# A change to a kernel

A Trainium2 kernel in Tile for eight cores. Each change is traced through the code before it is run; then its result is given, and at the end why.

## The inputs

From the reference program:

~~~python
D_MODEL = 1024
BATCH = 1
SEQ = 1024
DEPTH = 2
CHUNK = 64
Q_BLOCK = 128
HEAD_DIM = 64
ROPE_THETA = 10000.0
EPS = 1e-6
N_HEADS_TOTAL = D_MODEL // HEAD_DIM
SB_HEADS = N_HEADS_TOTAL // 4
SB_WIDTH = SB_HEADS * HEAD_DIM
SW_HEADS = N_HEADS_TOTAL // 2
SW_KV_HEADS = SW_HEADS // 4
SW_WINDOW = 128
SW_WINDOW_CHUNKS = SW_WINDOW // CHUNK
SW_WIDTH = SW_HEADS * HEAD_DIM
ML_HEADS = N_HEADS_TOTAL // 4
ML_NOPE = HEAD_DIM
ML_ROPE = HEAD_DIM // 2
ML_V = HEAD_DIM
ML_Q_RANK = D_MODEL // 4
ML_KV_RANK = D_MODEL // 8
ML_WIDTH = ML_HEADS * ML_V
MIX_WIDTH = SB_WIDTH + SW_WIDTH + ML_WIDTH
D_FF = 4 * D_MODEL
IN_SB = 3 * SB_WIDTH
IN_SW = SW_WIDTH + 2 * SW_KV_HEADS * HEAD_DIM
IN_ML = ML_Q_RANK + ML_KV_RANK + ML_ROPE
IN_WIDTH = IN_SB + IN_SW + IN_ML
kernel_name = "hybrid_stickbreak_swa_mla_block"
_drawn_inputs = setup_float32
def setup_float32(seed: int = 0) -> dict:
    key = jax.random.key(0)
    ks = jax.random.split(key, 16)
    def nrm(k, shape, scale):
        return jax.random.normal(k, shape, jnp.float32) * scale
    def gain(k, shape):
        return 1.0 + 0.02 * jax.random.normal(k, shape, jnp.float32)
    return {
        "x": nrm(ks[0], (BATCH, SEQ, D_MODEL), 1.0),
        "attn_norm": gain(ks[1], (DEPTH, D_MODEL)),
        "w_in": nrm(ks[2], (DEPTH, D_MODEL, IN_WIDTH), D_MODEL ** -0.5),
        "mla_q_norm": gain(ks[3], (DEPTH, ML_Q_RANK)),
        "mla_kv_norm": gain(ks[4], (DEPTH, ML_KV_RANK)),
        "w_mla_uq": nrm(ks[5], (DEPTH, ML_Q_RANK, ML_HEADS * (ML_NOPE + ML_ROPE)), ML_Q_RANK ** -0.5),
        "w_mla_ukv": nrm(ks[6], (DEPTH, ML_KV_RANK, ML_HEADS * (ML_NOPE + ML_V)), ML_KV_RANK ** -0.5),
        "sink_logits": nrm(ks[7], (DEPTH, SW_HEADS), 0.5),
        "group_norm": gain(ks[8], (DEPTH, MIX_WIDTH)),
        "w_out": nrm(ks[9], (DEPTH, MIX_WIDTH, D_MODEL), MIX_WIDTH ** -0.5),
        "mlp_norm": gain(ks[10], (DEPTH, D_MODEL)),
        "w_mlp_in": nrm(ks[11], (DEPTH, D_MODEL, D_FF), D_MODEL ** -0.5),
        "w_mlp_out": nrm(ks[12], (DEPTH, D_FF, D_MODEL), D_FF ** -0.5),
        "final_norm": gain(ks[13], (D_MODEL,)),
    }
def setup_float32(seed=0):
    import zlib
    import numpy as np
    out = dict(_drawn_inputs(seed))
    spreads = {}
    factors = {'mla_q_norm': 8.0,
     'mla_kv_norm': 4.655,
     'sink_logits': 8.0,
     'group_norm': 3.171,
     'mlp_norm': 3.036,
     'final_norm': 2.711}
    for name, (base, spread) in spreads.items():
        noise = np.random.default_rng([zlib.crc32(name.encode()), seed]).standard_normal(out[name].shape)
        drawn = base * np.exp(spread * noise) if base else spread * noise
        out[name] = __import__('jax').numpy.asarray(drawn.astype(out[name].dtype))
    for name, factor in factors.items():
        out[name] = (out[name] * factor).astype(out[name].dtype)
    return out
def setup_inputs():
    return {k: jnp.asarray(v).astype(jnp.bfloat16) for k, v in setup_float32(0).items()}
~~~

## The kernel

This version passes the check below. Parts that the changes do not touch are left out, as marked.

~~~python
import numpy as np
import ml_dtypes
import concourse.bass as bass
from concourse import mybir
BF = mybir.dt.bfloat16
F32 = mybir.dt.float32
HF = mybir.dt.float16
AF = mybir.ActivationFunctionType
OP = mybir.AluOpType
AX = mybir.AxisListType
EPS = 1e-6
ALL = ("core_a", "core_b", "hbm")
GROUPS = [list(range(8))]
NEG = -30000.0
L = 2
# ... lines 16 to 22 left out
def _const_tables():
# ... lines 24 to 27 left out
    ones = np.ones((128, 128))
# ... lines 29 to 40 left out
    common = np.concatenate([ident, negtri, negones, ones, ones / 128, ones / 256, ones / 512, ones / 1024, perm128, permml], axis=1)
    half = []
    for h in range(2):
# ... lines 44 to 47 left out
        kc = np.arange(256)[None, :] // 64
        lim = np.where(row < 64, h, 2 + h)
        ml = np.where(kc <= lim, 0.0, NEG)
        half.append(np.concatenate([sb, ml], axis=1))
    half = np.stack(half).reshape(256, 320)
# ... lines 53 to 60 left out
    cml = np.concatenate([np.ones((64, 1024)), c, c, np.zeros((32, 1024))])
    sml = np.concatenate([np.zeros((64, 1024)), s, s, np.zeros((32, 1024))])
    rope = np.stack([csw, ssw, cml, sml], axis=1)
    rope = rope.reshape(128, 4, 8, 128).transpose(2, 0, 1, 3).reshape(8 * 128, 512)
    return common, half, rope
def kernel(tc, ins, outs):
    nc = tc.nc
    bf = ml_dtypes.bfloat16
    common_np, half_np, rope_np = _const_tables()
# ... lines 70 to 76 stand in the diff
            tc.psum_pool(name="ps", bufs=1) as pp:
        def bank(b, shape=(128, 512), dt=F32, name="bank"):
            return pp.tile(list(shape), dt, tag=f"b{b}", name=name)
# ... lines 80 to 116 stand in the diff
            return i
        SY = mybir.DependencyInfo(mybir.DependencyClass.Sync, mybir.DependencyReason.DATA)
        def load(out, in_, src=None):
            d = nc.sync.dma_start(out=out, in_=in_)
            if src is not None:
                tc.add_manual_dep(d.ins, src.ins.name, SY, reason="prefetch order")
        def alloc_in():
            l = len(Wml)
            Wml.append(wp.tile([128, 8, 416], BF, tag="wml", name=f"wml{l}"))
            Wsb.append(wp.tile([128, 8, 768], BF, tag="wsb", name=f"wsb{l}"))
# ... lines 127 to 163 stand in the diff
        for k in range(8):
            T.transpose(xps[:, k, :], x_tok[:, 128 * k:128 * k + 128], identb[:])
        X = []
        for p, (c, n) in enumerate(PIECES):
            X.append(ap.tile([128, 8, n], F32, tag=f"x{p}", name=f"x{p}"))
            (V.tensor_copy if p % 2 == 0 else S.copy)(X[p][:], xps[:, :, c:c + n])
        gps = bank(0, (128, 64), F32, "gps")
# ... lines 171 to 186 stand in the diff
        def rsqrt_eps(out, ms):
            n = int(np.prod(out.shape[1:]))
            lg = tp.tile([128, 256], F32, tag="lg", name="lg")
            view = lg[:, 0:n]
            if len(out.shape) == 3:
                view = view.rearrange("p (a b) -> p a b", b=128)
            act_exp(view, ms, AF.Ln, bias=epst[:])
            act_exp(out, view, AF.Exp, scale=-0.5)
        def a2a(pairs, stream, pattern="R p S f -> S p R f", rep=None):
# ... lines 196 to 204 left out
        o1024b = cp.tile([128, 128], BF, name="o1024b")
        V.tensor_copy(o1024b[:], o1024)
        def scaled(src, col, n, name):
            t = tp2.tile([128, 8, n], F32, tag="xgn", name=name)
            V.tensor_tensor(t[:], src, gains[:, col:col + 8].unsqueeze(2).to_broadcast([128, 8, n]), OP.mult)
            return t
        def piece_rstd(x, p, n, b, name):
            sq = tp2.tile([128, 8, n], BF, tag="sqp", name="sqp_" + name)
            S.activation(sq[:], x[:], AF.Square)
            ps = bank(b, (128, 128), F32, "ms_" + name)
            for k in range(8):
                T.matmul(ps[:, 0:n], o1024, sq[:, k, :], start=(k == 0), stop=(k == 7))
            rs = tp2.tile([128, 2, n], F32, tag="rs", name="rs_" + name)
            act_exp(rs[:, 0, :], ps[:, 0:n], AF.Ln, bias=epst[:])
            act_exp(rs[:, 1, :], rs[:, 0, :], AF.Exp, scale=-0.5)
            return rs[:, 1, :]
        class Proj:
            def __init__(self, l):
                self.l = l
                self.h = []
                self.s_ml = ap.tile([96, 8, 128], HF, tag="s_ml", name="s_ml")
                self.s_mlq = ap.tile([96, 8, 64], HF, tag="s_mlq", name="s_mlq")
                self.s_vml = ap.tile([128, 8, 64], HF, tag="s_vml", name="s_vml")
                self.s_sb = ap.tile([64, 8, 192], HF, tag="s_sb", name="s_sb")
# ... lines 229 to 234 stand in the diff
                c, n = PIECES[ps[0]][0], sum(PIECES[p][1] for p in ps)
                hT = ap.tile([128, 8, n], HF, tag=f"hT{ps[0]}_{n}", name=f"hT{ps[0]}")
                self.h.append((c, n, hT))
                for p in ps:
                    pc, pn = PIECES[p]
# ... lines 240 to 250 stand in the diff
                for k in range(8):
                    T.matmul(self.lat[64:96, 3, c:c + n], Wml[l][:, k, 384:416], hT[:, k, :], start=(k == 0), stop=(k == 7))
# ... lines 253 to 271 stand in the diff
                S.activation(sql[:], lat[:, 0:3, :], AF.Square)
# ... lines 273 to 282 stand in the diff
                T.matmul(lms[:, 1, :], o128, sql[:, 2, :], start=True, stop=True)
                lr = tp.tile([128, 2, 128], F32, tag="lr", name="lr")
                rsqrt_eps(lr[:], lms[:])
                self.cT = cT = tp.tile([128, 3, 128], HF, tag="cT", name="cT")
                for m, gc, li in ((0, 48 + 2 * l, 0), (1, 49 + 2 * l, 0), (2, 52 + l, 1)):
                    V.scalar_tensor_tensor(cT[:, m, :], lat[:, m, :], gains[:, gc:gc + 1], lr[:, li, :], OP.mult, OP.mult)
            def send_sb(self):
                sbp, sbv = self.sbp, self.sbv
                sview = self.s_sb[:].rearrange("p (t q h) f -> p t q h f", t=2, q=2)
                for par in range(2):
                    r0 = 64 * par
                    S.copy(sview[:, :, par, :, 128:192], sbp[r0:r0 + 64, 0:2, :].rearrange("p t (h f) -> p t h f", h=2))
                    for hh in range(2):
                        V.tensor_copy(sview[:, :, par, hh, 0:128], sbp[r0:r0 + 64, 2:4, :])
                vv = self.s_vsb[:].rearrange("p (j h) f -> p j h f", h=2)
                for hh in range(2):
                    S.copy(vv[:, :, hh, :], sbv[:].rearrange("p (j f) -> p j f", f=64))
                r_sb = ap.tile([64, 8, 192], HF, tag="r_sb", name="r_sb")
                r_vsb = ap.tile([128, 8, 64], HF, tag="r_vsb", name="r_vsb")
                a2a([(r_sb[:], self.s_sb[:]), (r_vsb[:], self.s_vsb[:])], "sb")
                return r_sb, r_vsb
            def up(self):
                l, cT = self.l, self.cT
                qml = bank(3, (128, 4, 128), F32, "qml")
                for j in range(4):
                    for k in range(2):
                        T.matmul(qml[0:96, j, :], Wuq[l][:, k, 96 * j:96 * j + 96], cT[:, k, :], start=(k == 0), stop=(k == 1))
                kml = bank(4, (128, 4, 128), F32, "kml")
                for j in range(4):
                    T.matmul(kml[0:64, j, :], Wukv[l][:, 128 * j:128 * j + 64], cT[:, 2, :], start=True, stop=True)
                vml = bank(5, (128, 256), F32, "vml")
                T.matmul(vml[:].rearrange("p (j f) -> p j f", f=64), cT[:, 2, :], Wukv[l][:].rearrange("p (j f) -> p j f", f=128)[:, :, 64:128], start=True, stop=True)
                self.qml, self.kml, self.vml = qml, kml, vml
            def send_ml(self):
# ... lines 317 to 336 left out
                r_ml = ap.tile([96, 8, 128], HF, tag="r_ml", name="r_ml")
                r_mlq = ap.tile([96, 8, 64], HF, tag="r_mlq", name="r_mlq")
                r_vml = ap.tile([128, 8, 64], HF, tag="r_vml", name="r_vml")
                a2a([(r_ml[:], s_ml[:]), (r_mlq[:], s_mlq[:]), (r_vml[:], s_vml[:])], "ml")
                return r_ml, r_mlq, r_vml
            def send_sw(self):
                swq, swkv, s_sw, s_vsw = self.swq, self.swkv, self.s_sw, self.s_vsw
                wa = tp.tile([128, 5, 128], HF, tag="wa", name="wa")
                wb = tp.tile([128, 5, 128], HF, tag="wb", name="wb")
                for dst, ti in ((wa, 0), (wb, 1)):
                    V.tensor_tensor(dst[:, 0:4, :], swq[:], rope[:, ti:ti + 1, :].to_broadcast([128, 4, 128]), OP.mult)
                for dst, ti in ((wa, 0), (wb, 1)):
                    V.tensor_tensor(dst[:, 4, :], swkv[:, 0, :], rope[:, ti, :], OP.mult)
                wview = s_sw[:].rearrange("p (t q) f -> p t q f", q=2)
                for g in range(2):
                    S.copy(s_vsw[:, 4 * g:4 * g + 4, :], swkv[:, 1, 64 * g:64 * g + 64].unsqueeze(1).to_broadcast([128, 4, 64]))
                qrots = [bank(b, (128, 4, 128), F32, "qrot") for b in (7, 6)]
                krot = bank(0, (128, 2, 128), F32, "krot")
                for par in range(2):
# ... lines 356 to 358 left out
                    S.copy(wview[:, :, par, 0:128], qrots[par][0:64])
                for par in range(2):
                    c0 = 64 * par
                    T.matmul(krot[0:64, par, :], ident[:, c0:c0 + 64], wa[:, 4, :], start=True, stop=False)
                    T.matmul(krot[0:64, par, :], perm128[:, c0:c0 + 64], wb[:, 4, :], start=False, stop=True)
                for g in range(2):
                    V.tensor_copy(s_sw[:, 4 * g:4 * g + 4, 128:256], krot[0:64, g:g + 1, :].to_broadcast([64, 4, 128]))
                r_sw = ap.tile([64, 8, 256], HF, tag="r_sw", name="r_sw")
                r_vsw = ap.tile([128, 8, 64], HF, tag="r_vsw", name="r_vsw")
# ... lines 368 to 384 stand in the diff
            zv = [zb[b_][:, o_:o_ + 64 * (8 - kb)] for kb, (b_, o_) in enumerate(offs)]
            for kb in (1, 7, 2, 6, 3, 5, 4, 0):
                z = zv[kb]
                T.matmul(z.rearrange("p (r f) -> p r f", f=64), r_sb[:, kb, 0:128], r_sb[:, kb:8, 128:192], start=(kb < 5), stop=False, skip_group_check=True)
                T.matmul(z[:, 0:64], ident, sbmask, start=False, stop=True, skip_group_check=True)
            spw = ap.tile([128, 2, 8, 512], HF, tag="ys", name="spw")
            sp, wt = spw[:, 0], spw[:, 1]
            sps_i = []
            for kb in (7, 6, 5, 4, 3, 2, 1, 0):
                n = 64 * (8 - kb)
                sps_i.append(S.activation(sp[:, kb, 512 - n:512], zv[kb], AF.Softplus, scale=0.125))
            pre = S.preload_act_table_set("natural_log_exp_and_others")
            for i_ in sps_i:
# ... lines 398 to 406 stand in the diff
            G.tensor_copy(vwin[64:128, 1:8, :], r_vsw[64:128, 0:7, :])
            smx = [tp.tile([128, 4], F32, tag=f"smx{i}", name="smx") for i in range(2)]
            ssum = [tp.tile([128, 3, 4], F32, tag=f"ssum{i}", name="ssum") for i in range(2)]
            sub = [tp.tile([128, 4, 128], F32, tag=f"sub{i}", name="sub") for i in range(2)]
            pwn = [tp.tile([128, 4, 128], HF, tag=f"pwn{i}", name="pwn") for i in range(2)]
            ptw = [tp.tile([128, 4, 128], HF, tag=f"ptw{i}", name="ptw") for i in range(2)]
            o_sw = ap.tile([64, 8, 128], HF, tag="o_sw", name="o_sw")
            def sw_scores(i):
                swb = bank(6 + i, (128, 4, 128), F32, f"sw{i}")
                for r in range(4 * i, 4 * i + 4):
                    sc = swb[:, r % 4, :]
                    T.matmul(sc[64:128, :], r_sw[:, r, 64:128], r_sw[:, r, 128:256], start=True, stop=True, skip_group_check=True)
                    T.matmul(sc[0:64, 0:64], r_sw[:, r, 0:64], r_sw[:, r, 128:192], start=True, stop=True, skip_group_check=True)
                    if r > 0:
                        T.matmul(sc[0:64, 64:128], r_sw[:, r, 0:64], r_sw[:, r - 1, 192:256], start=True, stop=True, skip_group_check=True)
                    else:
                        V.memset(sc[0:64, 64:128], NEG)
                V.reduce_max(smx[i][:], swb[:], axis=AX.X)
                V.tensor_scalar(smx[i][:], smx[i][:], sink8[:, l:l + 1], None, OP.max)
                V.tensor_tensor(sub[i][:], swb[:], smx[i][:].unsqueeze(2).to_broadcast([128, 4, 128]), OP.subtract)
            def sw_exp(i):
                act_exp(sub[i][:], sub[i][:], AF.Exp, scale=0.125)
                act_exp(ssum[i][:, 1], smx[i][:], AF.Exp, bias=sinkb[:, l:l + 1], scale=-0.125)
                V.reduce_sum(ssum[i][:, 0], sub[i][:], axis=AX.X)
                V.tensor_tensor(ssum[i][:, 0], ssum[i][:, 0], ssum[i][:, 1], OP.add)
                V.reciprocal(ssum[i][:, 2], ssum[i][:, 0])
                V.tensor_tensor(pwn[i][:], sub[i][:], ssum[i][:, 2].unsqueeze(2).to_broadcast([128, 4, 128]), OP.mult)
            def sw_out(i):
                twb = bank(6 + i, (128, 4, 128), HF, "twb")
# ... lines 436 to 438 left out
                osw = bank(6 + i, (128, 4, 128), F32, f"osw{i}")
                for r in range(4 * i, 4 * i + 4):
                    oc = osw[0:64, r % 4, :]
                    T.matmul(oc[:, 64:128], r_vsw[:, r, :], ptw[i][:, r % 4, 64:128], start=True, stop=True, skip_group_check=True)
                    T.matmul(oc[:, 0:64], vwin[:, r, :], ptw[i][:, r % 4, 0:64], start=True, stop=True, skip_group_check=True)
                S.copy(o_sw[:, 4 * i:4 * i + 4, :], osw[0:64])
            pt = ap.tile([128, 8, 512], HF, tag="hm", name="pt")
            msc = 96.0 ** -0.5
            SBANK = ((5,), (3,), (2, 1), (0, 4))
            def ml_scores(i):
                ncol = 256 * (i + 1)
                halves = [(c, min(512, ncol - c)) for c in range(0, ncol, 512)]
                sbk = [bank(b, name=f"s{i}") for b in SBANK[i]]
                mx = tp2.tile([128, 4], F32, tag="mx", name="mx")
                for hi, (c, n) in enumerate(halves):
                    last = c + n == ncol
                    T.matmul(sbk[hi][:, 0:n].rearrange("p (b f) -> p b f", f=128), r_mlq[:, 2 * i:2 * i + 2, :].rearrange("p r f -> p (r f)"), r_ml[:, c // 128:(c + n) // 128, 0:128], start=True, stop=not last, skip_group_check=True)
                    if last:
                        T.matmul(sbk[hi][:, n - 256:n], ident, mlmask, start=False, stop=True, skip_group_check=True)
                    V.reduce_max(mx[:, hi:hi + 1], sbk[hi][:, 0:n], axis=AX.X)
                if len(halves) == 2:
                    V.tensor_tensor(mx[:, 0:1], mx[:, 0:1], mx[:, 1:2], OP.max)
                V.tensor_scalar(mx[:, 2:3], mx[:, 0:1], -msc, None, OP.mult)
                return ncol, halves, sbk, mx
            def ml_probs(i, st):
                ncol, halves, sbk, mx = st
# ... lines 465 to 471 stand in the diff
                V.tensor_scalar(pe[:, 0:ncol], pe[:, 0:ncol], sm[:, 2:3], None, OP.mult)
                tb = bank(SBANK[i][0], (128, 8, 128), HF, "tb")
                nb = ncol // 128
# ... lines 475 to 480 stand in the diff
                    nn = 64 * (8 - kk)
                    T.matmul(zv[kb][:, n - nn:n], negones, sp[:, kk, 512 - nn:512], start=False, stop=False, skip_group_check=True)
                T.matmul(zv[kb], negtri, sp[:, kb, 512 - n:512], start=False, stop=True, skip_group_check=True)
                return act_exp(wt[:, kb, 512 - n:512], zv[kb], AF.Exp, scale=0.125)
# ... lines 485 to 518 stand in the diff
            sw_out(0)
            osb = bank(4, name="osb")
            for kb in range(8):
# ... lines 522 to 528 stand in the diff
            st1 = ml_scores(1)
            st2 = ml_scores(2)
# ... lines 531 to 543 stand in the diff
                T.matmul(oml[0:64, c:512], r_vml[:, kb, :], pt[:, kb, c:512], start=(kb == 0), stop=(kb == 7), skip_group_check=True)
# ... lines 545 to 551 stand in the diff
            hxa = ap.tile([128, 4, 8, 8, 32], BF, tag="ys", name="hxa")
# ... lines 553 to 567 stand in the diff
            def mlp_norm():
                sq = tp.tile([128, 8, 128], BF, tag="sq", name="sq_mlp")
                for p, (c, n) in enumerate(PIECES):
                    S.activation(sq[:, :, c:c + n], x1[p][:], AF.Square)
                ms2 = bank(5, (128, 128), F32, "ms2")
                for k in range(8):
                    T.matmul(ms2[:], o1024, sq[:, k, :], start=(k == 0), stop=(k == 7))
                lg2 = tp.tile([128, 256], F32, tag="lg", name="lg2")
                act_exp(lg2[:, 0:128], ms2[:], AF.Ln, bias=epst[:])
                act_exp(r2[:], lg2[:, 0:128], AF.Exp, scale=-1.0)
            def mlp_in(p):
                c, n = PIECES[p]
                nt = 8 * n
                hm = ap.tile([128, 4, nt], BF, tag=f"hm{p % 2}", name="hm")
                for m in range(4):
                    hp = bank(m % 2, name="hp")
                    for k in range(8):
# ... lines 585 to 591 stand in the diff
                nt = 8 * n
                ys = ysa[:, p % 2]
                yr = yra[:, p]
                for m2 in range(4):
                    yp = bank(2 + m2 % 2, name="yp")
                    for mm in range(2):
                        m = 2 * m2 + mm
                        for k in range(4):
                            T.matmul(yp[:, mm * nt:mm * nt + nt], W2[l][:, k, 128 * m:128 * m + 128], hm[:, k, :], start=(k == 0), stop=(k == 3))
                    dst = ys[:, :, 2 * m2:2 * m2 + 2, :].rearrange("p r m f -> p m r f")
                    src = yp[:, 0:2 * nt].rearrange("p (m r f) -> p m r f", m=2, f=n)
                    if m2 % 2:
                        V.tensor_copy(dst, src)
                    else:
                        S.copy(dst, src)
                a2a([(yr, ys.rearrange("p r m f -> p r (m f)"))], f"rs{p}")
            def reduce_piece(p):
                c, n = PIECES[p]
                red = bank(4, name="red")
                for r in range(8):
                    T.matmul(red[:, 0:8 * n], identb[:], yra[:, p, r, :], start=(r == 0), stop=(r == 7))
                dl = tp2.tile([128, 8, n], F32, tag="pe", name="dl")
                V.tensor_tensor(dl[:], red[:, 0:8 * n].rearrange("p (m f) -> p m f", f=n), r2[:, c:c + n].unsqueeze(1).to_broadcast([128, 8, n]), OP.mult)
                X[p] = ap.tile([128, 8, n], F32, tag=f"x{p}", name=f"x{p}")
                return V.tensor_tensor(X[p][:], dl[:], x1[p][:], OP.add)
            if l + 1 == L:
                oall = wp.tile([128, 8, 1024], BF, tag="wo", name="oall")
            def final_piece(p):
                c, n = PIECES[p]
                xs = scaled(X[p][:], 56, n, "xf")
                r = piece_rstd(X[p], p, n, 5, "fin")
                oT = ap.tile([128, 8, n], BF, tag=f"oT{p % 2}", name="oT")
                V.tensor_tensor(oT[:], xs[:], r.unsqueeze(1).to_broadcast([128, 8, n]), OP.mult)
                ops = bank(6 + p % 2, (128, 8, 128), BF, "ops")
                for k in range(8):
                    T.transpose(ops[0:n, k, :], oT[:, k, :], identb[:])
                ofin = ap.tile([128, 1024], BF, tag=f"ofin{p % 2}", name="ofin")
                S.copy(ofin[c:c + n, 0:512], ops[0:n, 0:4].rearrange("p k f -> p (k f)"))
                V.tensor_copy(ofin[c:c + n, 512:1024], ops[0:n, 4:8].rearrange("p k f -> p (k f)"))
                a2a([(oall[c:c + n], ofin[c:c + n, :])], f"ag{p}", rep="R p f -> S p R f")
                nc.sync.dma_start(out=outs[0][0].rearrange("(r p) d -> p r d", p=128)[c:c + n], in_=oall[c:c + n])
            last = l + 1 == L
            hm = mlp_in(0)
            mlp_out(0, hm)
            mlp_norm()
            hm = mlp_in(1)
            mlp_out(1, hm)
            hm = mlp_in(2)
# ... lines 640 to 663 stand in the diff
~~~

## The check

Each version is built for the chip and then run in the instruction-level simulator with its race detector on. The run must end, and the outputs must be finite and agree with the reference within bounds. A version can fail by a data race, a semaphore race, a deadlock, NaN or inf, wrong values, a read of memory that it has not written, or a refusal by the build. The simulator fills memory that was never written with NaN and refuses most reads of bytes that still belong to an earlier tile. Tile gives a tile its slot at its first write; tiles of one tag take their slots in the order in which the code first writes them, while other ready work may be reordered; a deadlock over slots is found when the kernel is built.

## Change 1, to the kernel above

~~~diff
--- before.py
+++ after.py
@@ -70,7 +70,6 @@
     common_d = nc.inline_tensor(common_np.astype(np.float16), name="k_common")
     half_d = nc.inline_tensor(half_np.astype(np.float16), name="k_half")
     rope_d = nc.inline_tensor(rope_np.astype(np.float32), name="k_rope")
-    pid = nc.sync.partition_id()
     V, S, T, G = nc.vector, nc.scalar, nc.tensor, nc.gpsimd
     with tc.sbuf_pool(name="const", bufs=1) as cp, tc.sbuf_pool(name="wts", bufs=1) as wp, \
             tc.sbuf_pool(name="act", bufs=1) as ap, tc.sbuf_pool(name="tmp", bufs=1) as tp, tc.sbuf_pool(name="tmp2", bufs=2) as tp2, \
@@ -80,37 +79,36 @@
         x_tok = ap.tile([128, 1024], BF, name="x_tok")
         nc.sync.dma_start(out=x_tok[:], in_=ins["x"][0])
         common = cp.tile([128, 10, 128], HF, name="common")
-        nc.scalar.dma_start(out=common[:], in_=common_d[:, :].rearrange("p (a b) -> p a b", b=128))
+        nc.sync.dma_start(out=common[:], in_=common_d[:, :].rearrange("p (a b) -> p a b", b=128))
         ident = common[:, 0, :]
         negtri, negones = common[:, 1, :], common[:, 2, :]
         ones, o128, o256, o512, o1024 = (common[:, j, :] for j in range(3, 8))
         perm128, permml = common[:, 8, :], common[:, 9, :]
+        exp_set = [S.preload_act_table_set("natural_log_exp_and_others")]
         identb = cp.tile([128, 128], BF, name="identb")
         nc.vector.tensor_copy(identb[:], ident)
         gst = cp.tile([64, 128], BF, name="gst")
         nc.vector.memset(gst[:], 0.0)
-        for l in range(L):
-            nc.scalar.dma_start(out=gst[8 * l:8 * l + 8, :], in_=ins["attn_norm"][l].rearrange("(k p) -> k p", p=128))
-            nc.scalar.dma_start(out=gst[16 + 8 * l:24 + 8 * l, :], in_=ins["mlp_norm"][l].rearrange("(k p) -> k p", p=128))
-            nc.scalar.dma_start(out=gst[32 + 8 * l:40 + 8 * l, :], in_=ins["group_norm"][l].rearrange("(k p) -> k p", p=128))
-            nc.scalar.dma_start(out=gst[48 + 2 * l:50 + 2 * l, :], in_=ins["mla_q_norm"][l].rearrange("(k p) -> k p", p=128))
-            nc.scalar.dma_start(out=gst[52 + l:53 + l, :], in_=ins["mla_kv_norm"][l].rearrange("(k p) -> k p", p=128))
-        nc.scalar.dma_start(out=gst[56:64, :], in_=ins["final_norm"].rearrange("(k p) -> k p", p=128))
+        sink1 = cp.tile([1, 2], BF, name="sink1")
+        with tc.issue_after(exp_set[0].ins):
+            for r0, nm, pat in ((0, "attn_norm", "l (k p) -> (l k) p"), (48, "mla_q_norm", "l (k p) -> (l k) p"), (52, "mla_kv_norm", "l (k p) -> (l k) p"),
+                                (16, "mlp_norm", "l (k p) -> (l k) p"), (32, "group_norm", "l (k p) -> (l k) p"), (56, "final_norm", "(k p) -> k p")):
+                src = ins[nm].rearrange(pat, p=128)
+                nc.scalar.dma_start(out=gst[r0:r0 + src.shape[0], :], in_=src)
+            nc.scalar.dma_start(out=sink1[:], in_=ins["sink_logits"].rearrange("l o -> o l"))
         epst = cp.tile([128, 1], F32, name="epst")
         nc.vector.memset(epst[:], EPS)
-        sink1 = cp.tile([1, 2], BF, name="sink1")
-        nc.scalar.dma_start(out=sink1[:], in_=ins["sink_logits"].rearrange("l o -> o l"))
         half = cp.tile([128, 320], HF, name="half")
         rope = cp.tile([128, 4, 128], F32, name="rope")
+        pid = nc.gpsimd.partition_id()
         hsel = pid % 2
-        nc.sync.dma_start(out=half[:], in_=half_d[bass.ds(hsel * 128, 128), :])
-        nc.sync.dma_start(out=rope[:], in_=rope_d[bass.ds(pid * 128, 128), :].rearrange("p (a b) -> p a b", b=128))
+        nc.gpsimd.dma_start(out=rope[:], in_=rope_d[bass.ds(pid * 128, 128), :].rearrange("p (a b) -> p a b", b=128))
+        nc.gpsimd.dma_start(out=half[:], in_=half_d[bass.ds(hsel * 128, 128), :])
         sbmask, mlmask = half[:, 0:64], half[:, 64:320]
         Wml, Wsb, Wsw, Wuq, Wukv, Wo, W1, W2 = [], [], [], [], [], [], [], []
         NS = mybir.DependencyInfo(mybir.DependencyClass.NoSync, mybir.DependencyReason.DATA)
         def after(a, b):
             tc.add_manual_dep(a.ins, b.ins.name, NS, reason="order")
-        exp_set = [S.preload_act_table_set("natural_log_exp_and_others")]
         def act_exp(*a, **k):
             i = S.activation(*a, **k)
             after(i, exp_set[0])
@@ -127,37 +125,37 @@
             Wsw.append(wp.tile([128, 8, 768], BF, tag="wsw", name=f"wsw{l}"))
             Wuq.append(wp.tile([128, 2, 384], BF, tag="wuq", name=f"wuq{l}"))
             Wukv.append(wp.tile([128, 512], BF, tag="wukv", name=f"wukv{l}"))
-        def load_in_ml(l, src=None):
+        def chunks_in(l):
             wv = ins["w_in"][l].rearrange("(k p) n -> p k n", p=128)
+            out = []
             for k0 in (0, 4):
-                load(Wml[l][:, k0:k0 + 4, :], wv[:, k0:k0 + 4, 1536:1952], src)
-            load(Wuq[l][:], ins["w_mla_uq"][l].rearrange("(k p) n -> p k n", p=128), src)
-            load(Wukv[l][:], ins["w_mla_ukv"][l], src)
-        def load_in_s(l, which, src=None):
-            wv = ins["w_in"][l].rearrange("(k p) n -> p k n", p=128)
-            t, lo = ((Wsb[l], 0), (Wsw[l], 768))[which]
-            for k0 in (0, 4):
-                load(t[:, k0:k0 + 4, :], wv[:, k0:k0 + 4, lo:lo + 768], src)
-        def load_out(l, src=None):
+                out.append([(Wml[l][:, k0:k0 + 4, :], wv[:, k0:k0 + 4, 1536:1952])])
+            out.append([(Wuq[l][:], ins["w_mla_uq"][l].rearrange("(k p) n -> p k n", p=128)), (Wukv[l][:], ins["w_mla_ukv"][l])])
+            for t, lo in ((Wsb[l], 0), (Wsw[l], 768)):
+                for k0 in (0, 4):
+                    out.append([(t[:, k0:k0 + 4, :], wv[:, k0:k0 + 4, lo:lo + 768])])
+            return out
+        def chunks_out(l):
             Wo.append(wp.tile([128, 8, 1024], BF, tag="wo", name=f"wo{l}"))
-            wv = ins["w_out"][l].rearrange("(k p) n -> p k n", p=128)
-            for k0 in range(0, 8, 2):
-                load(Wo[l][:, k0:k0 + 2, :], wv[:, k0:k0 + 2, :], src)
-        def load_mlp(l, src=None):
             W1.append(wp.tile([128, 8, 512], BF, tag="w1", name=f"w1{l}"))
             W2.append(wp.tile([128, 4, 1024], BF, tag="w2", name=f"w2{l}"))
-            wv = ins["w_mlp_in"][l].rearrange("(k p) n -> p k n", p=128)
-            for k0 in range(0, 8, 4):
-                load(W1[l][:, k0:k0 + 4, :], wv[:, k0:k0 + 4, :], src)
-            wv = ins["w_mlp_out"][l].rearrange("(k p) n -> p k n", p=128)
-            for k0 in range(0, 4, 2):
-                load(W2[l][:, k0:k0 + 2, :], wv[:, k0:k0 + 2, :], src)
+            out = []
+            for t, nm, kc, ks in ((Wo, "w_out", 8, 2), (W1, "w_mlp_in", 8, 4), (W2, "w_mlp_out", 4, 2)):
+                wv = ins[nm][l].rearrange("(k p) n -> p k n", p=128)
+                for k0 in range(0, kc, ks):
+                    out.append([(t[l][:, k0:k0 + ks, :], wv[:, k0:k0 + ks, :])])
+            return out
+        pending = []
+        def feed(src=None):
+            if pending:
+                for o, i in pending.pop(0):
+                    load(o, i, src)
         alloc_in()
-        load_in_ml(0)
-        load_in_s(0, 0)
-        load_in_s(0, 1)
-        load_out(0)
-        load_mlp(0)
+        pending.extend(chunks_in(0))
+        order = [0, 1, 3, 4, 2, 5, 6]
+        pending[:] = [pending[i] for i in order]
+        while pending:
+            feed()
         PIECES = [(0, 32), (32, 32), (64, 32), (96, 32)]
         NP = len(PIECES)
         xps = bank(2, (128, 8, 128), BF, "xps")
@@ -171,16 +169,17 @@
         T.matmul(gps[:], gst[:], ident[0:64, 0:64], start=True, stop=True)
         gains = cp.tile([128, 64], F32, name="gains")
         V.tensor_copy(gains[:], gps[:])
-        sps = bank(1, (128, 2), F32, "sps")
-        T.matmul(sps[:], ones[0:1, :], sink1[:], start=True, stop=True)
+        gO = cp.tile([64, L, 16], F32, name="gO")
+        for q in range(2):
+            V.tensor_copy(gO[:].rearrange("p l (k q) -> p q (l k)", q=2)[:, q], gains[64 * q:64 * q + 64, 32:48])
         sinkb = cp.tile([128, 2], F32, name="sinkb")
-        V.tensor_copy(sinkb[:], sps[:])
         sink8 = cp.tile([128, 2], F32, name="sink8")
-        V.tensor_scalar(sink8[:], sps[:], 8.0, None, OP.mult)
+        def load_sinks():
+            sps = bank(5, (128, 2), F32, "sps")
+            T.matmul(sps[:], ones[0:1, :], sink1[:], start=True, stop=True)
+            V.tensor_copy(sinkb[:], sps[:])
+            V.tensor_scalar(sink8[:], sps[:], 8.0, None, OP.mult)
         pin = tc.keep_in_program_order
-        def fold_out(l):
-            for k in range(8):
-                pin(V.tensor_scalar(Wo[l][:, k, :], Wo[l][:, k, :], gains[:, 32 + 8 * l + k:33 + 8 * l + k], None, OP.mult))
         def fold_w1(l):
             for k in range(8):
                 pin(V.tensor_scalar(W1[l][:, k, :], W1[l][:, k, :], gains[:, 16 + 8 * l + k:17 + 8 * l + k], None, OP.mult))
@@ -229,6 +228,7 @@
                 self.s_vsb = ap.tile([128, 8, 64], HF, tag="s_vsb", name="s_vsb")
                 self.s_sw = ap.tile([64, 8, 256], HF, tag="s_sw", name="s_sw")
                 self.s_vsw = ap.tile([128, 8, 64], HF, tag="s_vsw", name="s_vsw")
+                self.swq = self.sbv = None
                 self.lat = bank(6, (128, 4, 128), F32, "lat")
                 self.sbp = bank(7, (128, 4, 128), F32, "sbp")
             def norm(self, ps):
@@ -240,11 +240,9 @@
                     xs = scaled(X[p][:], 8 * self.l, pn, "xs")
                     r = piece_rstd(X[p], p, pn, 5, "attn")
                     V.tensor_tensor(hT[:, :, pc - c:pc - c + pn], xs[:], r.unsqueeze(1).to_broadcast([128, 8, pn]), OP.mult)
-            def qk(self):
+            def qk(self, i=-1):
                 l = self.l
-                c, n, hT = self.h[-1]
-                if len(self.h) == 1:
-                    self.swq = None
+                c, n, hT = self.h[i]
                 for m in range(3):
                     for k in range(8):
                         T.matmul(self.lat[:, m, c:c + n], Wml[l][:, k, 128 * m:128 * m + 128], hT[:, k, :], start=(k == 0), stop=(k == 7))
@@ -253,19 +251,26 @@
                 for m in range(4):
                     for k in range(8):
                         T.matmul(self.sbp[:, m, c:c + n], Wsb[l][:, k, 128 * m:128 * m + 128], hT[:, k, :], start=(k == 0), stop=(k == 7))
-            def qk_sw(self):
+            def sv(self, i=-1):
+                l = self.l
+                if self.sbv is None:
+                    self.sbv = bank(2, (128, 256), F32, "sbv")
+                c, n, hT = self.h[i]
+                for k in range(8):
+                    T.matmul(self.sbv[c:c + n, :], hT[:, k, :], Wsb[l][:, k, 512:768], start=(k == 0), stop=(k == 7))
+            def sw(self, i=-1):
                 l = self.l
                 if self.swq is None:
                     self.swq = bank(0, (128, 4, 128), F32, "swq")
                     self.swkv = bank(1, (128, 2, 128), F32, "swkv")
-                for c, n, hT in self.h:
-                    for m in range(4):
-                        for k in range(8):
-                            T.matmul(self.swq[:, m, c:c + n], Wsw[l][:, k, 128 * m:128 * m + 128], hT[:, k, :], start=(k == 0), stop=(k == 7))
+                c, n, hT = self.h[i]
+                for m in range(4):
                     for k in range(8):
-                        T.matmul(self.swkv[:, 0, c:c + n], Wsw[l][:, k, 512:640], hT[:, k, :], start=(k == 0), stop=(k == 7))
-                    for k in range(8):
-                        T.matmul(self.swkv[c:c + n, 1, :], hT[:, k, :], Wsw[l][:, k, 640:768], start=(k == 0), stop=(k == 7))
+                        T.matmul(self.swq[:, m, c:c + n], Wsw[l][:, k, 128 * m:128 * m + 128], hT[:, k, :], start=(k == 0), stop=(k == 7))
+                for k in range(8):
+                    T.matmul(self.swkv[:, 0, c:c + n], Wsw[l][:, k, 512:640], hT[:, k, :], start=(k == 0), stop=(k == 7))
+                for k in range(8):
+                    T.matmul(self.swkv[c:c + n, 1, :], hT[:, k, :], Wsw[l][:, k, 640:768], start=(k == 0), stop=(k == 7))
             def latents(self):
                 l, lat = self.l, self.lat
                 sql = tp.tile([128, 3, 128], BF, tag="sql", name="sql")
@@ -273,10 +278,6 @@
                 self.kra = kra = tp.tile([96, 2, 128], HF, tag="kra", name="kra")
                 V.tensor_tensor(kra[64:96, 0, :], lat[64:96, 3, :], rope[64:96, 2, :], OP.mult)
                 V.tensor_tensor(kra[64:96, 1, :], lat[64:96, 3, :], rope[64:96, 3, :], OP.mult)
-                self.sbv = bank(2, (128, 256), F32, "sbv")
-                for c, n, hT in self.h:
-                    for k in range(8):
-                        T.matmul(self.sbv[c:c + n, :], hT[:, k, :], Wsb[l][:, k, 512:768], start=(k == 0), stop=(k == 7))
                 lms = bank(5, (128, 2, 128), F32, "lms")
                 T.matmul(lms[:, 0, :], o256, sql[:, 0, :], start=True, stop=False)
                 T.matmul(lms[:, 0, :], o256, sql[:, 1, :], start=False, stop=True)
@@ -368,17 +369,28 @@
                 a2a([(r_sw[:], s_sw[:]), (r_vsw[:], s_vsw[:])], "sw")
                 return r_sw, r_vsw
         pr = Proj(0)
-        pr.norm(range(NP))
-        pr.qk()
+        for ps in ((0, 1), (2, 3)):
+            pr.norm(ps)
+            pr.qk()
         for l in range(L):
-            pr.latents()
-            r_sb, r_vsb = pr.send_sb()
-            pr.qk_sw()
+            if l == 0:
+                pr.sv(0)
+                pr.sv(1)
+                pr.latents()
+                r_sb, r_vsb = pr.send_sb()
+                pr.sw(0)
+                pr.sw(1)
+            else:
+                pr.sv()
+                pr.latents()
+                r_sb, r_vsb = pr.send_sb()
+                pr.sw()
             pr.up()
+            if l == 0:
+                load_sinks()
             r_sw, r_vsw = pr.send_sw()
             r_ml, r_mlq, r_vml = pr.send_ml()
-            if l + 1 < L:
-                alloc_in()
+            pending.extend(chunks_out(l))
             rO = ap.tile([64, 16, 128], HF, tag="rO", name="rO")
             offs = [(0, 0), (1, 0), (2, 0), (3, 0), (4, 0), (3, 320), (2, 384), (1, 448)]
             zb = [bank(i, name=f"z{i}") for i in range(5)]
@@ -398,9 +410,8 @@
                 after(i_, exp_set[0])
                 after(pre, i_)
             exp_set[0] = pre
-            if l + 1 < L:
-                load_in_ml(l + 1, sps_i[3])
-                load_in_s(l + 1, 0, sps_i[3])
+            for i_ in (0, 3, 5, 7):
+                feed(sps_i[i_])
             vwin = tp.tile([128, 8, 64], HF, tag="vwin", name="vwin")
             G.memset(vwin[64:128, 0, :], 0.0)
             G.tensor_copy(vwin[0:64, :, :], r_vsw[0:64, :, :])
@@ -465,7 +476,7 @@
                 pe = tp2.tile([128, 1024], HF, tag="pe", name="pe")
                 sm = tp2.tile([128, 4], F32, tag="sm", name="sm")
                 for hi, (c, n) in enumerate(halves):
-                    act_exp(pe[:, c:c + n], sbk[hi][:, 0:n], AF.Exp, bias=mx[:, 2:3], scale=msc, accum_out=sm[:, hi:hi + 1])
+                    e = act_exp(pe[:, c:c + n], sbk[hi][:, 0:n], AF.Exp, bias=mx[:, 2:3], scale=msc, accum_out=sm[:, hi:hi + 1])
                 if len(halves) == 2:
                     V.tensor_tensor(sm[:, 0:1], sm[:, 0:1], sm[:, 1:2], OP.add)
                 V.reciprocal(sm[:, 2:3], sm[:, 0:1])
@@ -475,6 +486,7 @@
                 for kb in range(nb):
                     T.transpose(tb[:, kb, :], pe[:, 128 * kb:128 * kb + 128], ident)
                 V.tensor_copy(pt[:, 0:nb, 128 * i:128 * i + 128], tb[:, 0:nb, :])
+                return e
             def sb_weights(kb):
                 n = 64 * (8 - kb)
                 for kk in range(7, kb, -1):
@@ -485,34 +497,38 @@
             sqo = ap.tile([64, 16, 128], BF, tag="s_sw", name="sqo")
             rg = tp.tile([128, 3, 128], HF, tag="rg", name="rg")
             oN = ap.tile([128, 8, 128], HF, tag="oN", name="oN")
+            rOg = ap.tile([64, 16, 128], HF, tag="rOg", name="rOg")
             wps = []
             def group_out(g):
                 a, b, mat = ((0, 4, o256), (4, 12, o512), (12, 16, o256))[g]
                 gms = bank(5, (128, 128), F32, "gms")
+                G.tensor_tensor(rOg[:, a:b, :], rO[:, a:b, :], gO[:, l, a:b].unsqueeze(2).to_broadcast([64, b - a, 128]), OP.mult)
                 mid = (a + b) // 2
                 S.activation(sqo[:, a:mid, :], rO[:, a:mid, :], AF.Square)
                 V.tensor_tensor(sqo[:, mid:b, :], rO[:, mid:b, :], rO[:, mid:b, :], OP.mult)
                 for j in range(a, b):
                     T.matmul(gms[:], mat[0:64, :], sqo[:, j, :], start=(j == a), stop=(j == b - 1))
                 rsqrt_eps(rg[:, g, :], gms[:])
-                src = rO[:, a:b, :].rearrange("p (k q) f -> p k q f", q=2)
+                src = rOg[:, a:b, :].rearrange("p (k q) f -> p k q f", q=2)
                 nk = (b - a) // 2
                 for par in range(2):
                     V.tensor_tensor(oN[64 * par:64 * par + 64, a // 2:b // 2, :], src[:, :, par, :], rg[0:64, g:g + 1, :].to_broadcast([64, nk, 128]), OP.mult)
                 if not wps:
-                    wps.extend(bank(6 + i, (128, 4, 128), F32, f"wps{i}") for i in range(2))
-                for t0, t1 in (((0, 128),) if g < 2 else ((0, 32), (32, 64), (64, 128))):
+                    wps.extend(bank(6 + i, (128, 8, 64), F32, f"wps{i}") for i in range(2))
+                for h in range(2):
                     for m in range(8):
                         for k in range(a // 2, b // 2):
-                            T.matmul(wps[m // 4][:, m % 4, t0:t1], Wo[l][:, k, 128 * m:128 * m + 128], oN[:, k, t0:t1], start=(k == 0 and m % 4 == 0), stop=(k == 7), skip_group_check=True)
+                            T.matmul(wps[h][:, m, :], Wo[l][:, k, 128 * m:128 * m + 128], oN[:, k, 64 * h:64 * h + 64], start=(k == 0 and m == 0), stop=(k == 7), skip_group_check=True)
             sw_scores(0)
             sw_scores(1)
             st0 = ml_scores(0)
             for kb in (7, 6, 5, 4):
-                sb_weights(kb)
+                e = sb_weights(kb)
+            feed(e)
             sw_exp(0)
             for kb in (3, 2):
-                sb_weights(kb)
+                e = sb_weights(kb)
+            feed(e)
             sw_exp(1)
             for kb in (1, 0):
                 sb_weights(kb)
@@ -522,7 +538,7 @@
                 n = 64 * (8 - kb)
                 T.matmul(osb[0:64, 512 - n:512], r_vsb[:, kb, :], wt[:, kb, 512 - n:512], start=(kb == 0), stop=(kb == 7), skip_group_check=True)
             o_sb = ap.tile([64, 8, 64], HF, tag="o_sb", name="o_sb")
-            osb_i = S.copy(o_sb[:], osb[0:64, :].rearrange("p (r f) -> p r f", f=64))
+            S.copy(o_sb[:], osb[0:64, :].rearrange("p (r f) -> p r f", f=64))
             a2a([(rO[:, 0:4, :].rearrange("p j (h f) -> p (j h) f", h=2), o_sb[:])], "osb")
             sw_out(1)
             a2a([(rO[:, 4:12, :], o_sw[:])], "osw")
@@ -531,13 +547,10 @@
             ml_probs(0, st0)
             ml_probs(1, st1)
             st3 = ml_scores(3)
-            ml_probs(2, st2)
-            if l + 1 < L:
-                load_in_s(l + 1, 1, osb_i)
-            if l == 0:
-                fold_out(0)
+            feed(ml_probs(2, st2))
+            feed(ml_probs(3, st3))
             group_out(0)
-            ml_probs(3, st3)
+            group_out(1)
             oml = bank(1, name="oml")
             for kb in range(8):
                 c = 128 * (kb // 2)
@@ -545,7 +558,6 @@
             o_ml = ap.tile([64, 8, 64], HF, tag="o_ml", name="o_ml")
             S.copy(o_ml[:], oml[0:64, :].rearrange("p (r f) -> p r f", f=64))
             a2a([(rO[:, 12:16, :].rearrange("p j (h f) -> p (j h) f", h=2), o_ml[:])], "oml")
-            group_out(1)
             fold_w1(l)
             group_out(2)
             x1, hx, xg = [], [], []
@@ -553,15 +565,14 @@
             for p, (c, n) in enumerate(PIECES):
                 xg.append(ap.tile([128, 8, n], BF, tag=f"xg{p}", name=f"xg{p}"))
                 hx.append(hxa[:, p])
-                for i in range(2):
-                    V.tensor_tensor(xg[p][:, 4 * i:4 * i + 4, :], wps[i][:, :, c:c + n], X[p][:, 4 * i:4 * i + 4, :], OP.add)
+                V.tensor_tensor(xg[p][:], wps[p // 2][:, :, c % 64:c % 64 + n], X[p][:], OP.add)
                 a2a([(hx[p], xg[p][:])], f"ag{p}", rep="R p k f -> S p R k f")
             for p, (c, n) in enumerate(PIECES):
                 x1.append(ap.tile([128, 8, n], F32, tag=f"x1{p}", name=f"x1{p}"))
-                for i in range(2):
-                    x1_i = V.tensor_tensor(x1[p][:, 4 * i:4 * i + 4, :], wps[i][:, :, c:c + n], X[p][:, 4 * i:4 * i + 4, :], OP.add)
+                V.tensor_tensor(x1[p][:], wps[p // 2][:, :, c % 64:c % 64 + n], X[p][:], OP.add)
             if l + 1 < L:
-                load_out(l + 1, x1_i)
+                alloc_in()
+                pending.extend(chunks_in(l + 1))
             yra = ap.tile([128, 4, 8, 256], BF, tag="yra", name="yra")
             ysa = ap.tile([128, 2, 8, 8, 32], BF, tag="hm", name="ysa")
             r2 = ap.tile([128, 128], F32, tag="r2", name="r2")
@@ -585,7 +596,9 @@
                         T.matmul(hp[:, 0:nt].rearrange("p (r f) -> p r f", f=n), W1[l][:, k, 128 * m:128 * m + 128], hx[p][:, :, k, :], start=(k == 0), stop=(k == 7))
                     rl = tp2.tile([128, 512], BF, tag="rl", name="rl")
                     S.activation(rl[:, 0:nt], hp[:, 0:nt], AF.Relu)
-                    V.tensor_tensor(hm[:, m, :], rl[:, 0:nt], rl[:, 0:nt], OP.mult)
+                    h_i = V.tensor_tensor(hm[:, m, :], rl[:, 0:nt], rl[:, 0:nt], OP.mult)
+                    if m % 2 == 0:
+                        feed(h_i)
                 return hm
             def mlp_out(p, hm):
                 c, n = PIECES[p]
@@ -640,24 +653,28 @@
             reduce_piece(0)
             if last:
                 final_piece(0)
-            else:
-                fold_out(l + 1)
             mlp_out(2, hm)
             hm = mlp_in(3)
             reduce_piece(1)
             if last:
                 final_piece(1)
-            mlp_out(3, hm)
-            reduce_piece(2)
-            if last:
+                mlp_out(3, hm)
+                reduce_piece(2)
                 final_piece(2)
                 reduce_piece(3)
                 final_piece(3)
             else:
                 pr = Proj(l + 1)
-                pr.norm((0, 1, 2))
+                pr.norm((0, 1))
+                mlp_out(3, hm)
                 pr.qk()
-                x2_i = reduce_piece(3)
+                reduce_piece(2)
+                pr.norm((2,))
+                pr.sv(0)
+                pr.sw(0)
+                reduce_piece(3)
+                pr.qk(1)
                 pr.norm((3,))
+                pr.sv(1)
+                pr.sw(1)
                 pr.qk()
-                load_mlp(l + 1, x2_i)
~~~

### Trace

1. Hunks in order.
- `pid` moves from `nc.sync` to `nc.gpsimd`. The `half` and `rope` DMAs move to the gpsimd queue, `common` to sync.
- The gain DMAs become six merged ones into `gst`, under `tc.issue_after`. The first table preload moves up.
- Weight loads become lists `pending`, drained by `feed`.
- `gO` [64,2,16] is added. The sinks move into `load_sinks`, bank 1 to bank 5. `fold_out` is gone.
- `Proj` gets `qk(i)`, `sv(i)`, `sw(i)`; `sbv` (bank 2) leaves `latents`.
- Layer 0 norms in two halves of 64 columns. `hT` tags change.
- `group_out` gains the gpsimd product `rOg`. `wps` becomes two [128,8,64] banks (6, 7) split by token half.
- `ml_probs(3)` moves before `group_out(0)`, `group_out(1)` before `oml`.
- `xg`/`x1` adds are one per piece. The tail of layer 0 is rearranged.

2. Gains. `"l (k p) -> (l k) p"` on [2,1024] gives 16 rows: attention 0–15, mlp 16–31, group 32–47. [2,256] gives 4 rows at 48, [2,128] gives 2 at 52, and final gives 8 at 56. The old code put layer `l` at `8 * l`, `16 + 8 * l`, `32 + 8 * l`, `48 + 2 * l`, `52 + l`, which are the same rows. Rows 54 and 55 come from the memset. `sink1` is now created before its DMA. `exp_set` exists before `issue_after` uses it and before `act_exp`.

3. `pid` and its users: register and DMA are now both on gpsimd, so no foreign register is used. `rope_d` and `rope` are both F32, `half_d` and `half` both HF, so no cast occurs. Tile tracks the DMA writes against the later `rope` and mask reads. Closed for the printed uses.

4. Do all chunks arrive before use? `chunks_in` gives 2 + 1 + 2 + 2 = 7 entries, and `order` is a permutation of 0..6. The `while pending` loop drains all for layer 0.
`chunks_out(l)` gives 4 + 2 + 2 = 8. Four go at `for i_ in (0, 3, 5, 7)` (all of `Wo`), two at `feed(e)` (all of `W1`), and two after `ml_probs(2)` and `ml_probs(3)` (all of `W2`). `group_out(0)`, `fold_w1(l)` and `mlp_out` come later in the code.
For layer 1 inputs, each `mlp_in` feeds at m = 0 and m = 2: p=0 Wml, Wml; p=1 Wuq/Wukv, Wsb; p=2 Wsb, Wsw; p=3 Wsw, then an empty call. The seventh is issued in `mlp_in(3)`, before `Proj(l + 1)` is used. In layer 1 `pending` is empty before its own `chunks_out(1)`. Every chunk lands ahead of its reader.

5. Could the loads deadlock over slots? `Wml[1]` and its fellows need layer 0's projections finished, which they are before `mlp_in(0)`. `Wo[1]` needs layer 0's `group_out(2)`, `W1[1]` needs `mlp_in(3)`, `W2[1]` needs `mlp_out(3)`; all precede the layer-1 feeds. The sources `sps_i`, `e`, `h_i` precede each DMA, and `sb_weights` and `ml_probs` both return an activation. `oall` takes tag `wo` after the last `Wo[1]` read. No cycle.

6. `load_sinks` in bank 5: `up` writes `vml` in bank 5, and its reader is in `send_ml`, which follows `load_sinks`. Is `sps` then stuck? Its first matmul must wait until `vml` is released, while other ready work may go ahead. `send_sw` and `send_ml` read neither `sinkb` nor `sink8` in their printed lines. Lines 317 to 336 are left out, but reading `vml` into `s_vml` has no visible need of `sps`. So `vml` is read, `sps` is written, and the two V instructions free it. The next bank-5 tile in the printed lines is that of `ml_scores(0)`, later in code. First sink reads are in `sw_scores` and `sw_exp`, after the writes. The values are written once and kept in `cp` for layer 1. No cycle appears.

7. Layer 0 projection. `h` = [(0,64), (64,64)]. `qk()` runs after each norm with i = -1, so both are covered; `sv(0)`, `sv(1)`, `sw(0)`, `sw(1)` cover the rest. `sbv` rows 0–63 and 64–127 are whole quadrants. Bank 2 held `xps`, read before; bank 0 held `gps`, copied to `gains`; bank 1 is now unused before `swkv`.

8. Layer 1 projection. `norm((0, 1))` reads `X[0]`, `X[1]` after `reduce_piece(0)` and `(1)`. `qk()` takes h[0] = (0,64). `norm((2,))` follows `reduce_piece(2)`; `sv(0)`, `sw(0)` take h[0]. After `reduce_piece(3)`, `qk(1)` takes (64,32). `norm((3,))` appends (96,32), `sv(1)` and `sw(1)` take (64,32), and `qk()` takes (96,32). At the loop top `sv()` and `sw()` use h[-1] = (96,32). Every method sees all three.
Start partitions are 0, 64, 96 with widths 64, 32, 32, quadrant-aligned.
Banks: `lat`/`sbp` (6, 7) follow `wps`, whose last reads are the `x1` adds. `sbv` (2) follows the `yp` of `mlp_out(3)`, called before `sv(0)`. `swq`/`swkv` (0, 1) follow the `hp` of `mlp_in(3)`. `reduce_piece` uses 4, `piece_rstd` uses 5. No collision.

9. Does a later `start` ruin earlier pieces in one bank? The Trainium skill's PSUM page says `first_mm` clears bits over the bank and quadrants, not data. Each accumulation over k = 0..7 is written out whole before the next begins, in the same bank and on one engine, so finished columns keep their data.

10. `gO`. The view `"p l (k q) -> p q (l k)"` has strides l = 16, k = 2, mergeable as 8·2 = 16. Entry (l, 2k+q) at partition p gets `gains[64q+p, 32+8l+k]`. The old fold scaled `Wo[:, k, :]` row 64q+p by that gain, and `oN[64*par + p, k]` comes from `rO` head 2k+par. Same factor; the mean square is still taken from ungained `rO`. Values match.

11. `rOg` on gpsimd: all operands are SBUF, [64, b−a, 128], starting at partition 0, so the ban on PSUM is respected. Inputs are HF and F32, output HF; the skill describes the ordinary elementwise path there as fp32 compute and states no equal-dtype rule for a float product, which leaves a small doubt. The V reads of `rOg` at partition 0 pair with `rg[0:64]`, same quadrant. gpsimd waits for `osb` and `osw` collectives, issued earlier, before a later `oml` trigger; nothing in those waits needs `oml`.

12. `wps`: 8·64 = 512 F32, one bank. For h, `start` is true only at g = 0, m = 0, k = 0. At m = 1, k = 0 the bits are clear so it overwrites, and k = 1 adds. Group 1 runs k = 2..5, group 2 k = 6..7, both adding, `stop` at 7. Reads for p = 0..3 take `wps[0]` columns 0 and 32, then `wps[1]` columns 0 and 32: tokens 0, 32, 64, 96. Shapes [128,8,32] agree with `X[p]`.

13. Reordered `ml_probs(3)`: `tb` uses bank 0 after the s3 tile's exp, `gms` (5) follows `tb` of i=0, and `oml` (1) follows st2's second half. `pt` is complete before `oml`.

14. Space: `rOg` adds 4096 B and `gO` 128 B. `hT` tags fall from 2048+1536+512 to 1024+1024+512+512, 1024 less. Growth is about 3.2 KB; the full total cannot be formed from the printed lines.

15. Nothing found breaks a value, an order or a slot. The riskiest new access is `sps` in bank 5 while `vml` is still unread; it closes because tags are first written in code order and `vml`'s reader needs nothing of `sps`. Remaining doubt lies in the unseen `send_ml` lines and the gpsimd mixed-dtype product. The forecast is a pass.

Verdict before the run: it passes the check (chance of passing: 83 in 100).

### Result

The version passed the check.

## Why change 1 passed

A near version read memory that it had not written, or went out of bounds:

~~~text
concourse.bass_interp.WorkerFailure: Worker process crashed during simulation: 2 (exit code 1), 3 (exit code 1), 5 (exit code 1), 6 (exit code 1), 7 (exit code 1)
Worker 2 raised RuntimeError: Attempt to read data for psum tensor sbv_1706 (id: 91) accessed memory that's potentially conflicting with
- yp_1586 (line 78, id: 87)
(The other workers' errors are in this exception's `raised`, and on stderr.)
~~~

From that version to this one:

~~~diff
--- before.py
+++ after.py
@@ -671,8 +671,8 @@
                 reduce_piece(2)
                 pr.norm((2,))
-                pr.sv()
-                pr.sw()
+                pr.sv(0)
+                pr.sw(0)
                 reduce_piece(3)
-                pr.qk()
+                pr.qk(1)
                 pr.norm((3,))
                 pr.sv(1)
~~~

The place most easily broken is the index into `self.h` in layer 0's tail. `norm((0, 1))` appends (0,64) and `norm((2,))` appends (64,32). `sv` and `sw` then run for the first time, so the default `i=-1` would select the newest piece. `pr.sv(0)` and `pr.sw(0)` select columns 0–63, `pr.sv(1)` and `pr.sw(1)` select 64–95, and `pr.sv()` and `pr.sw()` at the loop top select 96–127. All 128 rows of `sbv` are written before `send_sb` reads `sbv[:]`.

In the near version `pr.sv()` took (64,32), `pr.sv(1)` took it again, and rows 0–63 of `sbv` were never written. `sbv` sits in bank 2, where `mlp_out` puts `yp` for even `m2`. The message names this pair: `sbv_1706` is read over `yp_1586`. The reader is likely the `S.copy(vv[:, :, hh, :], ...)` in `send_sb`. `swq` and `swkv` had the same gap, but the message does not name them. `qk()` and `qk(1)` agree there, since `self.h` held two entries.

The deciding rule comes from the check's text and the message: the simulator refuses most reads of bytes that still belong to an earlier tile, and it refused this read of `sbv`.

The trace in hindsight. The forecast was right. Step 8 decided it: it followed `self.h` call by call and found (0,64), (64,32) and (96,32) each covered for every method. Step 15 ranked `sps` in bank 5 as the riskiest access, while the near version broke at the `sv` and `sw` index that step 8 had closed. Step 6 rested on left-out lines of `send_ml`, and step 11 left the mixed-dtype gpsimd product open. The pass settles both for the build and simulator only; a chip run is not run.

To carry over. When a method that processed every stored piece is split into per-piece calls with a default of the newest piece, list the stored pieces at each call and check that every method's calls together cover all rows and columns of its PSUM tile that its reader reads, before that reader.
